# A change to a kernel

A Trainium2 kernel in raw Bass. Each change is traced through the code before it is run; then its result is given, and at the end why.

## The inputs

From the reference program:

~~~python
D_MODEL = 1024
BATCH = 1
SEQ = 512
DEPTH = 1
N_HEADS = 8
HEAD_DIM = 64
ATTN_WIDTH = N_HEADS * HEAD_DIM
IDX_HEADS = 4
IDX_DIM = 64
TOPK_MAX = 256
Q_BLOCK = 128
POOL_WINDOWS = (2, 4, 8, 16)
POOL_GROUPS = 4
POOL_GROUP_DIM = 128
POOL_WIDTH = POOL_GROUPS * POOL_GROUP_DIM
D_FF = 2816
CONV_WIDTH = 3
EPS = 1e-6
N_MOD = 6
IN_SIZES = (ATTN_WIDTH, ATTN_WIDTH, ATTN_WIDTH,
            IDX_HEADS * IDX_DIM, IDX_DIM, IDX_HEADS,
            POOL_WIDTH,
            D_MODEL, D_MODEL)
IN_TOTAL = sum(IN_SIZES)
kernel_name = "hybrid_dsa_pool_convffn_block"
_drawn_inputs = setup_inputs
def setup_inputs(seed: int = 0) -> dict:
    key = jax.random.key(seed)
    ks = jax.random.split(key, 20)
    f = jnp.float32
    D = D_MODEL
    nrm = lambda k, shape, fan: jax.random.normal(k, shape, f) * (fan ** -0.5)
    return {
        "x": jax.random.normal(ks[0], (BATCH, SEQ, D), f),
        "c": jax.random.normal(ks[1], (BATCH, D), f),
        "w_ada": nrm(ks[2], (DEPTH, D, N_MOD * D), D) * 0.5,
        "b_ada": jax.random.normal(ks[3], (DEPTH, N_MOD * D), f) * 0.02,
        "norm1_g": 1.0 + 0.05 * jax.random.normal(ks[4], (DEPTH, D), f),
        "w_in": nrm(ks[5], (DEPTH, D, IN_TOTAL), D),
        "q_norm_g": 1.0 + 0.05 * jax.random.normal(ks[6], (DEPTH, HEAD_DIM), f),
        "k_norm_g": 1.0 + 0.05 * jax.random.normal(ks[7], (DEPTH, HEAD_DIM), f),
        "w_attn_br": nrm(ks[8], (DEPTH, ATTN_WIDTH, D), ATTN_WIDTH),
        "w_pool_grp": nrm(ks[9], (DEPTH, POOL_GROUPS, POOL_GROUP_DIM, POOL_GROUP_DIM), POOL_GROUP_DIM),
        "pool_scale": 1.0 + 0.1 * jax.random.normal(ks[10], (DEPTH, POOL_WIDTH), f),
        "w_pool_br": nrm(ks[11], (DEPTH, POOL_WIDTH, D), POOL_WIDTH),
        "w_out": nrm(ks[12], (DEPTH, D, D), D),
        "norm2_g": 1.0 + 0.05 * jax.random.normal(ks[13], (DEPTH, D), f),
        "w_up": nrm(ks[14], (DEPTH, D, 2 * D_FF), D),
        "conv_w": nrm(ks[15], (DEPTH, CONV_WIDTH, 2 * D_FF), CONV_WIDTH),
        "conv_b": jax.random.normal(ks[16], (DEPTH, 2 * D_FF), f) * 0.02,
        "w_down": nrm(ks[17], (DEPTH, D_FF, D), D_FF),
    }
def setup_inputs(seed=0):
    import zlib
    import numpy as np
    out = dict(_drawn_inputs(seed))
    spreads = {}
    factors = {'norm1_g': 3.005,
     'q_norm_g': 8.0,
     'k_norm_g': 8.0,
     'pool_scale': 3.569,
     'norm2_g': 3.736,
     'conv_b': 8.0}
    for name, (base, spread) in spreads.items():
        noise = np.random.default_rng([zlib.crc32(name.encode()), seed]).standard_normal(out[name].shape)
        drawn = base * np.exp(spread * noise) if base else spread * noise
        out[name] = __import__('jax').numpy.asarray(drawn.astype(out[name].dtype))
    for name, factor in factors.items():
        out[name] = (out[name] * factor).astype(out[name].dtype)
    return out
~~~

## The kernel

This version passes the check below. Parts that the changes do not touch are left out, as marked.

~~~python
from contextlib import ExitStack
import concourse.bass as bass
from concourse import mybir
F32 = mybir.dt.float32
F32R = mybir.dt.float32r
ALU = mybir.AluOpType
ACT = mybir.ActivationFunctionType
AX_X = mybir.AxisListType.X
P = 128
S, D, FF = 512, 1024, 2816
H, HD = 8, 64
IH = 4
# ... lines 13 to 15 left out
NT = S // P
KD = D // P
# ... lines 18 to 22 left out
C_Q, C_K, C_V, C_QI, C_KI = 0, 512, 1024, 1536, 1792
C_U = C_KI + HD + IH
C_GA, C_GP = C_U + 512, C_U + 512 + D
V_ADA, V_NORM1, V_NORM2, V_POOL, V_Q, V_K, V_END = 0, 48, 56, 64, 68, 69, 70
# ... lines 27 to 30 left out
NSTAGE = 3
NRING = 3
NBANK = 3
# ... lines 34 to 38 left out
STEPS = NT * H
SLOTS = STEPS + 5
ORDER = (0, 3, 1, 2)
FILLERS = tuple((kind, m + n) for kind, m in (("gp", 2), ("pb", 0), ("gp", 4), ("pb", 2), ("gp", 6), ("pb", 4),
                                              ("pb", 6), ("ga", 0), ("ga", 2)) for n in range(2))
MC, WC = 480, NT * 2 * H
# ... lines 45 to 50 left out
FIRST_AT = (512, 640, 768, 0, 128, 256, 384)
FIRST_BANK = (3, 4, 0, 1, 2, 5, 6)
# ... lines 53 to 58 stand in the diff
    return range(IH * (n - 1), IH * n) if n else ()
def step_of(t):
    pair, r = divmod(t, 2 * NT)
    return 2 * pair + r % 2, ORDER[r // 2]
# ... lines 63 to 68 stand in the diff
    "u": ("in", C_U, KD, "act", 2), "k": ("in", C_K, KD, "act", 2),
    "gp": ("in", C_GP, KD, "act", 2), "ga": ("in", C_GA, KD, "act", 2), "pb": ("pb", 0, KA, "dve", 4),
    "ab": ("ab", 0, KA, "dve", 4),
}
class Schedule:
    def __init__(self):
        self.items = []
        self.last_use = []
        self.open = {}
        self.units = []
        self.item_of = []
        self.unit = {}
        self.chunk = {}
        self.bank = []
# ... lines 83 to 85 left out
        self.before = []
# ... lines 87 to 91 left out
    def house(self, home=None):
        if home is None:
            home = ("ring", self.ringed % NRING)
            self.ringed += 1
        self.home.append(home)
    def split(self, item, part, name=None, home=None):
        self.units.append((self.items[item][4] - self.items[item][3], part, P))
        self.house(home)
        self.item_of.append(item)
        self.last_use[item] = ("unit", len(self.units))
# ... lines 102 to 115 stand in the diff
    def values(self):
        for k0 in range(0, KD, 4):
            item = self.stage("in", (C_V,), k0, k0 + 4, NT)
            for part in range(2):
                self.units.append((2, part, S))
# ... lines 121 to 126 left out
    def block_rows(self, w, k0, k1, half, home=None):
# ... lines 128 to 134 left out
    def opens(self, name, drain, at=None):
        n = len(self.chunk)
        if at is None:
            banks = NBANK - 1 if name in FILLERS else NBANK
            at = self.ring = (self.ring + 1) % banks
        self.before.append(max((k for k in range(n) if self.bank[k] == at), default=None))
        self.bank.append(at)
        self.chunk[name] = n
        self.drains.append(drain)
    def product(self, kind, m):
# ... lines 145 to 151 left out
        w, c0, nk, drain, together = SOURCES[kind]
# ... lines 153 to 173 left out
    for half in range(2):
        for k0 in range(0, KD, 4):
# ... lines 176 to 184 left out
    for half in range(2):
        for k0 in range(0, KF, 4):
# ... lines 187 to 190 left out
def build_layer(nc, x, c, w_ada, b_ada, norm1_g, w_in, q_norm_g, k_norm_g, w_attn_br, w_pool_grp, pool_scale,
                w_pool_br, w_out, norm2_g, w_up, conv_w, conv_b, w_down, out):
    sch = schedule()
    drained_count = []
    so_far = {"act": 0, "dve": 0}
    for who in sch.drains:
        so_far[who] += 1
        drained_count.append((who, so_far[who]))
    ada = w_ada[0].rearrange("(k p) n -> p k n", p=P)
    weights = {
# ... lines 201 to 207 left out
    with ExitStack() as ctx:
        at = [nc.sbuf_base + (-nc.sbuf_base) % 32]
        def place(name, shape, dt, where=None):
            size = 4
            for n in shape[1:]:
                size *= n
            if where is None:
                where = at[0]
                at[0] += size + (-size) % 32
            return nc.alloc_sbuf_tensor_at(name, shape, dt, offset=where)
# ... lines 218 to 221 left out
        ident = place("ident", [P, P], F32)
        ones = place("ones", [P, P], F32)
        vec = place("vec", [P, V_END], F32)
        conv = place("conv", [P, (TAPS + 1) * 2 * KF], F32)
        csil = place("csil", [P, KD], F32)
        qgain = place("qgain", [P, 1], F32)
        mod = place("mod", [P, 6 * KD], F32)
        gs = place("gs", [P, 2, KD], F32)
        invn = place("invn", [P, PAD], F32)
        stat = place("stat", [P, 3, NT * 2 * H], F32)
        tstat = place("tstat", [P, 4, NT], F32)
# ... lines 233 to 240 left out
        hT_at = at[0]
# ... lines 242 to 245 left out
        def arena(name, shape, dt, kb):
            return place(name, shape, dt, base + int(kb * K1))
        xT = arena("xT", [P, KD, S], F32, 0)
        rows = arena("rows", [P, 3, P], F32, 48)
# ... lines 250 to 259 stand in the diff
        kraw = arena("kraw", [P, KA, S], F32, 24)
        sq = [[arena(f"sq{part}_{n}", [P, S], F32, ((84, 86, 28, 30), (84, 86, 93, 95))[part][n]) for n in range(KA)]
# ... lines 262 to 275 left out
        wsum = [[arena(f"wsum{g}_{n}", [P, PAD + S], F32, (68.125, 16)[g] + 2.0625 * n) for n in range(2)]
                for g in range(2)]
        pmean = [arena(f"pmean{n}", [P, S], F32, 72.25 + 2 * n) for n in range(2)]
# ... lines 279 to 285 stand in the diff
        eps = arena("eps", [P, 1], F32, 107)
        halves = arena("halves", [P, 32], F32, 107.0625)
        gate_row = arena("gate_row", [P, D], F32, 97)
# ... lines 289 to 306 left out
        banks = [ctx.enter_context(nc.psum_tensor(f"bank{n}", [P, S], F32)) for n in range(8)]
# ... lines 308 to 314 stand in the diff
        def accumulator(j):
            return {3: macc_rows, 4: macc_gain}.get(j, macc)
        def column_bank(j):
            return {3: PT[0], 4: OB}[j]
        def sem(name):
            return ctx.enter_context(nc.semaphore(name))
# ... lines 321 to 324 left out
        wgrp_in = sem("wgrp_in")
# ... lines 326 to 332 stand in the diff
        consts = sem("consts")
# ... lines 334 to 337 left out
        drained = {"act": sem("drained_act"), "dve": sem("drained_dve")}
        act_step = sem("act_step")
        dve_step = sem("dve_step")
        rows_t = sem("rows_t")
        c_in = sem("c_in")
        c_t = sem("c_t")
        c_kept = sem("c_kept")
        x_square = sem("x_square")
        c_silu = sem("c_silu")
# ... lines 347 to 352 stand in the diff
        first_ok = sem("first_ok")
        sums_ok = sem("sums_ok")
        mod_sum = sem("mod_sum")
        first_mod = sem("first_mod")
        row_ok = sem("row_ok")
        col_ok = sem("col_ok")
# ... lines 359 to 397 left out
        pt_ok = sem("pt_ok")
        pv_ok = sem("pv_ok")
        head_hi = sem("head_hi")
        head_lo = sem("head_lo")
# ... lines 402 to 425 left out
        class Progress:
            def __init__(self, eng, step):
                self.eng, self.step, self.n, self.last = eng, step, {}, None
            def did(self, ins, signal=None):
                signal = self.step if signal is None else signal
                self.n[id(signal)] = self.n.get(id(signal), 0) + 1
                ins.then_inc(signal, 1)
                self.last = (signal, self.n[id(signal)])
                return self.last
            def settle(self, mark=None):
                signal, n = mark or self.last
                self.eng.wait_ge(signal, n)
        def bank(name):
            return banks[sch.bank[sch.chunk[name]]]
        def await_chunk(eng, name):
            if name not in FIRST:
                eng.wait_ge(used, sch.unit[name] + 1)
            elif name == FIRST[-1]:
                eng.wait_ge(used, KD)
            else:
                eng.wait_ge(first_ok, FIRST.index(name) + 1)
        def await_drained(eng, name):
            who, n = drained_count[sch.chunk[name]]
            eng.wait_ge(drained[who], n)
        def await_bank(eng, name):
            before = sch.before[sch.chunk[name]]
            if before is not None:
                who, n = drained_count[before]
                eng.wait_ge(drained[who], n)
# ... lines 455 to 459 left out
        def await_item(eng, n):
            eng.wait_ge(stage_in[n % NSTAGE], landed[n])
        def unit_source(n):
# ... lines 463 to 466 left out
            slot = stage[:, item % NSTAGE, :]
# ... lines 468 to 473 left out
            wide = sch.items[item][5] * P
            return slot[:, 0:nk * wide].rearrange("p (k n) -> p k n", n=wide)[:, :, part * P:(part + 1) * P]
        def unit_split(n, part):
            nk, _, columns = sch.units[n]
            kind, at_home = sch.home[n]
            slot = wsplit[:, at_home, part, :] if kind == "ring" else own[at_home][:, part, :]
# ... lines 480 to 484 left out
        def _(sp):
            def load_item(n):
                item = sch.items[n]
                if n >= NSTAGE:
                    sp.wait_ge(low, sch.last_use[n - NSTAGE][1])
                slot = stage[:, n % NSTAGE, :]
# ... lines 491 to 498 stand in the diff
                        sp.dma_start(slot[:, part * WU:(part + 1) * WU].rearrange("p (k n) -> p k n", n=P),
                                     weights[w][:, k0:k1, c0:c0 + P]).then_inc(stage_in[n % NSTAGE], 16)
                    return
                c0, = columns
                wide = chunks * P
# ... lines 504 to 514 stand in the diff
                             ).then_inc(ada_last_in[q], 16)
            for t in range(NT):
                sp.dma_start(xtok[:, t, :], x[0, t * P:(t + 1) * P, :]).then_inc(x_in[t], 16)
            def load_taps():
                taps = conv_w[0].rearrange("j (m p) -> (j m) p", p=P)
                sp.dma_start(rows[:, 1, :], taps[0:P, :]).then_inc(taps_in, 16)
                sp.dma_start(rows[0:TAPS * 2 * KF - P, 2, :], taps[P:TAPS * 2 * KF, :]).then_inc(taps_in, 16)
                sp.dma_start(rows[TAPS * 2 * KF - P:(TAPS + 1) * 2 * KF - P, 2, :],
# ... lines 523 to 535 stand in the diff
                    sp.dma_start(gate_row[:, :], b_ada[0:1, 5 * D:6 * D].to_broadcast([P, D])).then_inc(gate_in, 16)
# ... lines 537 to 545 stand in the diff
                half, t = divmod(n, NT)
                sp.wait_ge(out_ok, n + 1)
                sp.dma_start(out[0, t * P:(t + 1) * P, half * S:(half + 1) * S], ost[:, t, :]).then_inc(stored[t], 16)
            for t in range(NT):
                sp.wait_ge(stored[t], 32)
        @block.gpsimd
        def _(pool):
            pool.memset(ident[:, :], 0.0).then_inc(consts, 1)
            pool.memset(cap[:, :], -TAKEN_BELOW).then_inc(consts, 1)
            pool.memset(halves[:, :], 0.0).then_inc(consts, 1)
            pool.memset(ones[:, :], 1.0).then_inc(consts, 1)
            pool.memset(eps[:, :], EPS).then_inc(consts, 1)
            pool.memset(cpad[:, :, :], 0.0).then_inc(consts, 1)
# ... lines 559 to 575 left out
            def low_parts(upto):
                while summed[0] < upto:
                    n = summed[0]
                    pool.wait_ge(high, n + 1)
                    if unit_before(n) is not None:
                        pool.wait_ge(used, unit_before(n) + 1)
                    pool.tensor_tensor(unit_split(n, 1), unit_source(n), unit_split(n, 0).bitcast(F32),
                                       ALU.subtract).then_inc(low, 1)
                    summed[0] += 1
            adds = [0]
            def window_sums(g):
                pool.wait_ge(drained["act"], drained_count[sch.chunk["u", g]][1])
# ... lines 588 to 641 left out
        def _(act):
            me = Progress(act, act_step)
            made = [0]
            def high_parts(upto):
                while made[0] < min(upto, len(sch.units)):
                    n = made[0]
                    if sch.item_of[n] is None:
                        act.wait_ge(wgrp_in, 16)
                    else:
                        await_item(act, sch.item_of[n])
                    if unit_before(n) is not None:
                        act.wait_ge(used, unit_before(n) + 1)
                        act.wait_ge(low, unit_before(n) + 1)
                    me.did(act.activation(unit_split(n, 0), unit_source(n), ACT.Copy), high)
                    made[0] += 1
            def chunk(name):
                await_chunk(act, name)
# ... lines 659 to 668 stand in the diff
                me.settle()
            def token_roots(t0, t1):
                me.did(act.activation(tstat[:, 2, t0:t1], tstat[:, 0, t0:t1], ACT.Sqrt, bias=eps[:, 0:1],
                                      scale=1.0 / D), root_ok)
            token_squares(0)
            token_roots(0, 1)
# ... lines 675 to 712 stand in the diff
                me.did(act.activation(qiT[:, 0, m, :], bank(("qi", m))[:, :], ACT.Copy), part_hi)
            await_chunk(act, ("kw", 0))
            b = bank(("kw", 0))
            me.did(act.activation(wiT[0:IH, :], b[HD:HD + IH, :], ACT.Copy), wi_row)
# ... lines 717 to 743 left out
            def v_kept(t):
                if t == NT - 1:
                    act.wait_ge(used, sch.unit["v", KQ - 1] + 1)
                else:
                    act.wait_ge(v_done, t + 1)
                me.did(act.activation(vS[:, t, :, :], bank(("vt", t))[:, :].rearrange("p (h d) -> p h d", h=H),
                                      ACT.Copy), drained["act"])
# ... lines 751 to 836 left out
            def gate(n):
                chunk(("ga", n))
                if n == 0:
                    act.wait_ge(used, sch.unit["pb", KD - 1] + 1)
                if n >= 4:
                    act.wait_ge(m_ok, n - 3)
                me.did(act.activation(tga[:, n % 4, :], bank(("ga", n))[:, :], ACT.Tanh, scale=0.5), drained["act"])
# ... lines 844 to 850 stand in the diff
                        alibi_terms(t + 1)
                    h, i = step_of(t)
# ... lines 853 to 857 left out
                    me.did(act.activation(prob[:, t % 3, 0:n], logit[:, t % 2, 0:n], ACT.Exp,
# ... lines 859 to 869 stand in the diff
                        pool_gate(m)
# ... lines 871 to 874 left out
            def load_mid(n):
                if n == 0:
                    act.wait_ge(exp_ok, STEPS)
                if n == 1:
                    act.wait_ge(used, sch.unit["pb", KD - 1] + 1)
# ... lines 880 to 892 left out
            act.dma_start(gate_row[:, :], b_ada[0:1, 2 * D:3 * D].to_broadcast([P, D])).then_inc(gate_in, 16)
# ... lines 894 to 930 left out
            def h2_high(t, half):
                ks = slice(half * KD // 2, (half + 1) * KD // 2)
# ... lines 933 to 977 left out
        def _(dve):
            me = Progress(dve, dve_step)
            def copy_of(out_ap, in_ap):
# ... lines 981 to 987 stand in the diff
                dve.wait_ge(taps_t, 1)
                me.did(copy_of(conv[:, 0:P], OB[:, 0:P]))
                me.did(copy_of(conv[:, P:(TAPS + 1) * 2 * KF], OB[:, P:(TAPS + 1) * 2 * KF]), vecs)
            def mod_row_of(j, k):
# ... lines 992 to 1005 left out
                if k == 0:
                    if j == 2:
                        dve.wait_ge(used, sch.unit["mg", KA - 2] + 1)
# ... lines 1009 to 1038 left out
            def low_parts(upto):
                while lowered[0] < upto:
                    n = lowered[0]
                    dve.wait_ge(high, n + 1)
                    if unit_before(n) is not None:
                        dve.wait_ge(used, unit_before(n) + 1)
                    me.did(dve.tensor_tensor(unit_split(n, 1), unit_source(n), unit_split(n, 0).bitcast(F32),
# ... lines 1046 to 1077 stand in the diff
            def first_low(k):
                dve.wait_ge(h_hi, k + 1)
                me.did(dve.tensor_tensor(hT[:, 1, k, :], full1[:, k % 2, :], hT[:, 0, k, :].bitcast(F32),
                                         ALU.subtract), h_lo)
            dve.wait_ge(c_t, 1)
# ... lines 1083 to 1123 stand in the diff
            for m in range(2):
                dve.wait_ge(part_hi, m + 1)
                low_of(qiT[:, 1, m, :], bank(("qi", m))[:, :], qiT[:, 0, m, :], drained["dve"])
# ... lines 1127 to 1129 left out
            low_of(kiT[0:HD, 1, :], b[0:HD, :], kiT[0:HD, 0, :], drained["dve"])
            def query_low(n):
                dve.wait_ge(part_hi, 4 + n + 1)
                me.did(dve.scalar_tensor_tensor(out=qT[:, 1, n, :], in0=bank(("q", n))[:, :], scalar=qgain[:, 0:1],
                                                in1=qT[:, 0, n, :].bitcast(F32), op0=ALU.mult, op1=ALU.subtract),
                       drained["dve"])
# ... lines 1136 to 1326 left out
            def h2_low(t):
                for half in range(2):
                    ks = slice(half * KD // 2, (half + 1) * KD // 2)
# ... lines 1330 to 1381 left out
            for half in range(2):
                for t in range(NT):
                    if t == NT - 1:
                        done, waits = used, sch.unit["down", half, KF // 2 - 1] + 1
# ... lines 1386 to 1391 left out
        def _(pe):
# ... lines 1393 to 1417 left out
            def product(name, rhs):
                await_bank(pe, name)
                high_products(sch.unit[name], bank(name), rhs)
                low_products(sch.unit[name], bank(name), rhs)
            pe.wait_ge(consts, 13)
            pe.wait_ge(c_in, 16)
# ... lines 1424 to 1478 stand in the diff
            def first_products(k, made, part, a, names=FIRST, start=False, stop=False):
                pe.wait_ge(made, k + 1)
                pe.wait_ge((high, low)[a], k + 1)
# ... lines 1482 to 1509 stand in the diff
                first_products(KD - 1, h_hi, 0, 1, (name,), stop=True).then_inc(used if name == FIRST[-1] else first_ok, 1)
# ... lines 1511 to 1612 left out
            high_products(sch.unit["gp", 1], bank(("gp", 1)), hT)
# ... lines 1614 to 1620 stand in the diff
                        pe.wait_ge(k_lo, h // 2 + 1)
# ... lines 1622 to 1632 left out
                if 3 <= t < STEPS + 3:
# ... lines 1634 to 1637 left out
                    else:
                        pe.wait_ge(pt_ok, t - 4)
# ... lines 1640 to 1643 left out
                if filler(t) and t < STEPS + 3:
                    name, part = filler(t)
                    if part == "high":
# ... lines 1647 to 1668 stand in the diff
                for n in (m, m + 1):
# ... lines 1670 to 1757 left out
def kernel(**inputs):
# ... lines 1759 to 1764 left out
    for name in _INS:
        a = _np.ascontiguousarray(inputs[name])
        arrays[f"in_{name}_dram"] = a
        args.append(nc.dram_tensor(f"in_{name}_dram", a.shape, _mybir.dt.from_np(a.dtype), kind="ExternalInput").ap())
    for i, (shape, dtype) in enumerate(_OUTS):
        dt = _mybir.dt.from_np(_np.dtype(dtype))
        args.append(nc.dram_tensor(f"out_{i}_dram", shape, dt, kind="ExternalOutput").ap())
# ... lines 1772 to 1775 left out
~~~

## The check

Each version is built for the chip and then run in the instruction-level simulator with its race detector on. The run must end, and the outputs must be finite and agree with the reference within bounds. A version can fail by a data race, a semaphore race, a deadlock, NaN or inf, wrong values, a read of memory that it has not written, or a refusal by the build. The simulator fills memory that was never written with NaN and refuses most reads of bytes that still belong to an earlier tile.

## Change 1, to the kernel above

~~~diff
--- before.py
+++ after.py
@@ -53,6 +53,10 @@
 FIRST_COLUMNS = ((C_Q, 512, 0), (C_QI, 384, 512))
 KS = 896
 KQ = KD // 2
+WIDE = (1, 1, 1, 1, 2, 2)
+NQ = len(WIDE)
+AT = tuple(sum(WIDE[:q]) for q in range(NQ))
+SLICE_OF = tuple(q for q in range(NQ) for _ in range(WIDE[q]))
 THREE = ((0, 0), (0, 1), (1, 0))
 HALVES = (slice(0, S // 2), slice(S // 2, S))
 def index_steps(n):
@@ -63,6 +67,9 @@
 def finished(t):
     pair, r = divmod(t - 2 * NT - 4, 2 * NT)
     return pair if pair >= 0 and r == 0 else None
+def pair_products(t):
+    m, r = divmod(t - 2 * NT - 3, 2 * NT)
+    return m if m >= 0 and r == 0 else None
 def filler(t):
     return FILLERS[t // 2], "low" if t % 2 else "high"
 SOURCES = {
@@ -102,14 +109,13 @@
         if name is not None:
             self.unit[name] = len(self.units) - 1
     def first(self):
-        for q in range(KQ):
-            self.items.append(("first", "in", (C_Q, C_QI), 2 * q, 2 * q + 2, 1))
+        for k in range(KD):
+            self.items.append(("first", "in", (C_Q, C_QI), k, k + 1, 1))
             self.last_use.append(None)
-            for r in range(2):
-                self.units.append((1, r, KS))
-                self.house()
-                self.item_of.append(q)
-                self.last_use[q] = ("unit", len(self.units))
+            self.units.append((1, 0, KS))
+            self.house()
+            self.item_of.append(k)
+            self.last_use[k] = ("unit", len(self.units))
         for at, name in enumerate(FIRST):
             self.opens(name, "dve", FIRST_BANK[at])
         self.ring = NBANK - 1
@@ -250,10 +256,11 @@
         crow = arena("crow", [KD, P], F32, 49.5)
         junk = arena("junk", [P, 2, D], F32, 50)
         cpad = arena("cpad", [P, KD, 32], F32, 58)
-        xn = place("xn", [P, NT, D], F32, hT_at)
+        xn = arena("xn", [P, NT, D], F32, 62)
         full1 = arena("full1", [P, 2, S], F32, 80)
         rowsum = arena("rowsum", [P, S], F32, 84)
-        ada_first = [arena(f"ada_first{q}", [P, KD, S], F32, (16, 32, 62, 89)[q]) for q in range(KQ)]
+        ada_first = [arena(f"ada_first{q}", [P, KD, 2 * WIDE[q] * P], F32, (16, 32, 62, 89)[AT[q] // 2] + AT[q] % 2 * 8)
+                     for q in range(NQ)]
         qT = arena("qT", [P, 2, KA, S], F32R, 0)
         kT = arena("kT", [P, 2, KA, S], F32R, 16)
         vS = arena("vS", [P, NT, H, HD], F32, 32)
@@ -279,7 +286,7 @@
         pooled = [arena(f"pooled{n}", [P, 2, S], F32R, (103, 80)[n]) for n in range(2)]
         mix = arena("mix", [P, 2, KA, S], F32R, 48)
         ypool = arena("ypool", [P, KD, S], F32, 64)
-        pT = arena("pT", [P, 3, S], F32, 80)
+        pT = [arena(f"pT{e}", [P, NT, S], F32, (40, 80)[e]) for e in range(2)]
         logit = arena("logit", [P, 2, S], F32, 93)
         prob = arena("prob", [P, 3, S], F32, 97)
         macc = arena("macc", [P, D], F32, 103)
@@ -308,7 +315,6 @@
         SC, PT, OB = banks[3:5], banks[5:7], banks[7]
         HEADS = (OB, banks[2])
         SUMS = ((OB, OB), SC)
-        HALF_SUMS = (banks[6], OB)
         TURN = ((SC[1], PT[0]), (PT[1], OB))
         def gate_banks(n):
             return PT if n else (OB, banks[sch.bank[sch.chunk["wo", 1, 2]]])
@@ -326,7 +332,7 @@
         ada_row_in = [sem(f"ada_row_in{n}") for n in range(KD)]
         ada_mid_in = [sem(f"ada_mid_in{n}") for n in range(3)]
         ada_last_in = [sem(f"ada_last_in{q}") for q in range(KD // 2)]
-        ada_in = [[sem(f"ada_in{q}_{half}") for half in range(2)] for q in range(KQ)]
+        ada_in = [[sem(f"ada_in{q}_{half}") for half in range(2)] for q in range(NQ)]
         stage_in = [sem(f"stage_in{n}") for n in range(NSTAGE)]
         stored = [sem(f"stored{n}") for n in range(NT)]
         gate_in = sem("gate_in")
@@ -347,6 +353,9 @@
         c_pad = sem("c_pad")
         x_sum = sem("x_sum")
         x_t = sem("x_t")
+        vec_ok = sem("vec_ok")
+        last_t = sem("last_t")
+        last_kept = sem("last_kept")
         x_kept = [sem("x_kept_even"), sem("x_kept_odd")]
         xn_ok = sem("xn_ok")
         root_ok = sem("root_ok")
@@ -491,8 +500,8 @@
                 kind, w, columns, k0, k1, chunks = item
                 if kind == "first":
                     for c0, wide, c in FIRST_COLUMNS:
-                        sp.dma_start(slot[:, 0:2 * KS].rearrange("p (k n) -> p k n", n=KS)[:, :, c:c + wide],
-                                     weights[w][:, k0:k1, c0:c0 + wide]).then_inc(stage_in[n % NSTAGE], 16)
+                        sp.dma_start(slot[:, c:c + wide], weights[w][:, k0, c0:c0 + wide]
+                                     ).then_inc(stage_in[n % NSTAGE], 16)
                     return
                 if len(columns) == 2:
                     for part, c0 in enumerate(columns):
@@ -504,11 +513,20 @@
                 sp.dma_start(slot[:, 0:(k1 - k0) * wide].rearrange("p (k n) -> p k n", n=wide),
                              weights[w][:, k0:k1, c0:c0 + wide]).then_inc(stage_in[n % NSTAGE], 16)
             def load_first(q):
+                wide = WIDE[q] * P
+                if AT[q] == 4:
+                    sp.wait_ge(last_t, 1)
+                if WIDE[q] == 1:
+                    for j in range(2):
+                        c0 = j * D + AT[q] * P
+                        sp.dma_start(ada_first[q][:, :, j * P:(j + 1) * P], ada[:, :, c0:c0 + P]
+                                     ).then_inc(ada_in[q][0], 16)
+                    return
                 for half in range(2):
                     ks = slice(half * KQ, (half + 1) * KQ)
                     for j in range(2):
-                        c0 = j * D + 2 * q * P
-                        sp.dma_start(ada_first[q][:, ks, 2 * j * P:2 * (j + 1) * P], ada[:, ks, c0:c0 + 2 * P]
+                        c0 = j * D + AT[q] * P
+                        sp.dma_start(ada_first[q][:, ks, j * wide:(j + 1) * wide], ada[:, ks, c0:c0 + wide]
                                      ).then_inc(ada_in[q][half], 16)
             def load_last(q):
                 sp.dma_start(ada_last[q][:, :, :], ada[:, 2 * q:2 * q + 2, 5 * D:6 * D]
@@ -523,13 +541,13 @@
                               conv_b[0].rearrange("(m p) -> m p", p=P)).then_inc(taps_in, 16)
             def load_row(k):
                 if k % 4 == 0:
-                    sp.wait_ge(sums_ok, k // 4 + 2)
+                    sp.wait_ge(sums_ok, SLICE_OF[k // 2 + 1] + 1)
                 sp.dma_start(ada_row[k][:, :], ada[:, k, 3 * D:4 * D]).then_inc(ada_row_in[k], 16)
             for n, item in enumerate(sch.items):
-                if n < KQ:
-                    load_first(n)
-                if n == KQ + 4:
-                    sp.wait_ge(sums_ok, KQ)
+                if n in AT:
+                    load_first(AT.index(n))
+                if n == KD + 4:
+                    sp.wait_ge(sums_ok, SLICE_OF[5] + 1)
                     sp.dma_start(wgrp[:, :, :], w_pool_grp[0].rearrange("g c d -> c g d")).then_inc(wgrp_in, 16)
                 if item[:3] == ("w", "up", (3 * P, FF + 3 * P)):
                     sp.wait_ge(x2_ok, 2 * NT)
@@ -537,9 +555,9 @@
                     for q in range(KD // 2):
                         load_last(q)
                 load_item(n)
-                if n == 0:
+                if n == 1:
                     load_taps()
-                if n == KQ - 1:
+                if n == KD - 1:
                     for k in range(KD):
                         load_row(k)
             for n in range(2 * NT):
@@ -659,10 +677,13 @@
                 high_parts(sch.unit[name] + 1 + NRING)
             act.dma_start(crow[:, :], c[0].rearrange("(k p) -> k p", p=P)).then_inc(c_in, 16)
             act.wait_ge(consts, 5)
-            me.did(act.activation(tstat[:, 2, 0:1], ones[:, 0:1], ACT.Sqrt))
+            me.did(act.activation(tstat[:, 2, 1:2], ones[:, 0:1], ACT.Silu))
             for r, src in ((V_ADA, b_ada), (V_NORM1, norm1_g), (V_NORM2, norm2_g), (V_POOL, pool_scale)):
                 v = src[0].rearrange("(k p) -> k p", p=P)
                 act.dma_start(rows[r:r + v.shape[0], 0, :], v).then_inc(rows_in, 16)
+            act.wait_ge(c_kept, 1)
+            me.did(act.activation(csil[:, :], csil[:, :], ACT.Silu), c_silu)
+            me.did(act.activation(tstat[:, 2, 0:1], ones[:, 0:1], ACT.Sqrt))
             def token_squares(t):
                 act.wait_ge(x_in[t], 16)
                 me.did(act.activation(junk[:, 0, :], xtok[:, t, :], ACT.Square, accum_out=tstat[:, 0, t:t + 1]), x_sum)
@@ -675,38 +696,35 @@
             for r, src in ((V_Q, q_norm_g), (V_K, k_norm_g)):
                 act.dma_start(rows[r:r + 1, 0, :].rearrange("p (a d) -> p a d", a=2),
                               src.unsqueeze(1).to_broadcast([1, 2, HD])).then_inc(rows_in, 16)
+            act.wait_ge(x_square, 1)
+            token_roots(1, 2)
             token_squares(2)
-            act.wait_ge(x_square, 1)
-            token_roots(1, 3)
+            token_roots(2, 3)
             token_squares(3)
             token_roots(3, 4)
-            act.wait_ge(c_kept, 1)
-            me.did(act.activation(csil[:, :], csil[:, :], ACT.Silu), c_silu)
             def x_copy(k):
                 me.did(act.activation(xT[:, k, :], banks[k][:, :], ACT.Copy), x_kept[0])
             def h_high(k):
                 act.wait_ge(n_ok, k + 1)
                 me.did(act.activation(hT[:, 0, k, :], full1[:, k % 2, :], ACT.Copy), h_hi)
-            def half_row(r):
-                act.wait_ge(sums_ok, r + 1)
-                me.did(act.activation(rowsum[:, r * 2 * P:(r + 1) * 2 * P], HALF_SUMS[r][:, 0:2 * P], ACT.Copy), row_ok)
+            def row_sum(q):
+                n = 2 * WIDE[q] * P
+                act.wait_ge(sums_ok, q + 1)
+                me.did(act.activation(rowsum[:, 0:n], OB[:, 0:n], ACT.Copy), row_ok)
             act.wait_ge(x_t, NT)
+            x_copy(4)
+            row_sum(0)
+            x_copy(2)
+            high_parts(1)
             x_copy(6)
-            x_copy(2)
-            half_row(0)
-            x_copy(4)
-            high_parts(1)
             h_high(0)
-            half_row(1)
-            high_parts(2)
-            h_high(1)
-            for q in range(1, KQ):
-                act.wait_ge(sums_ok, q + 2)
-                me.did(act.activation(rowsum[:, :], OB[:, :], ACT.Copy), row_ok)
-                high_parts(2 * q + 1)
-                h_high(2 * q)
-                h_high(2 * q + 1)
-                high_parts(2 * q + 2)
+            act.wait_ge(last_t, 1)
+            me.did(act.activation(xT[:, KD - 1, :], OB[:, :], ACT.Copy), last_kept)
+            for q in range(1, NQ):
+                row_sum(q)
+                for k in range(AT[q], AT[q] + WIDE[q]):
+                    high_parts(k + 1)
+                    h_high(k)
             high_parts(KD + 1)
             for m in range(2):
                 await_chunk(act, ("qi", m))
@@ -844,7 +862,7 @@
             for t in range(SLOTS):
                 if finished(t) is not None:
                     m = finished(t)
-                    act.wait_ge(pv_ok, 2 * NT * (m + 1))
+                    act.wait_ge(pv_ok, 2 * (m + 1))
                     me.did(act.activation(qT[:, 0, m, :], HEADS[m % 2][:, :], ACT.Copy), head_hi)
                 if t < STEPS:
                     if t + 1 < STEPS:
@@ -859,11 +877,13 @@
                                           bias=sbias[:, t:t + 1], scale=stat[:, 2, r:r + 1],
                                           accum_out=ssum[:, t:t + 1]), exp_ok)
                 if 3 <= t < STEPS + 3:
-                    n = (step_of(t - 3)[1] + 1) * P
+                    h, i = step_of(t - 3)
                     act.wait_ge(prob_t, t - 2)
-                    if t >= 6:
-                        act.wait_ge(pv_ok, t - 5)
-                    me.did(act.activation(pT[:, (t - 3) % 3, 0:n], PT[(t - 3) % 2][:, 0:n], ACT.Copy), pt_ok)
+                    if h >= 2:
+                        act.wait_ge(pv_ok, 2 * (h // 2))
+                    me.did(act.activation(pT[h % 2][:, 0:i + 1, i * P:(i + 1) * P],
+                                          PT[(t - 3) % 2][:, 0:(i + 1) * P].rearrange("p (j n) -> p j n", n=P),
+                                          ACT.Copy), pt_ok)
                 if t and filler(t - 1)[1] == "low":
                     kind, m = filler(t - 1)[0]
                     if kind == "gp":
@@ -981,7 +1001,7 @@
                 return dve.tensor_copy(out_ap, in_ap)
             def vectors():
                 dve.wait_ge(rows_t, 1)
-                me.did(copy_of(vec[:, :], banks[2][:, 0:V_END]))
+                me.did(copy_of(vec[:, :], OB[:, 0:V_END]), vec_ok)
                 me.settle()
                 me.did(dve.tensor_scalar(qgain[:, :], vec[:, V_Q:V_Q + 1], HD ** -0.5, None, ALU.mult))
             def tap_vectors():
@@ -1046,32 +1066,23 @@
                                              ALU.subtract), low)
                     lowered[0] += 1
             def first_vectors(q):
-                ks, rows_at = slice(2 * q, 2 * q + 2), slice(KD + 2 * q, KD + 2 * q + 2)
-                dve.wait_ge(col_ok, q + 2)
-                me.did(dve.tensor_tensor(mod[:, ks], OB[:, MC:MC + 2], vec[:, V_ADA + 2 * q:V_ADA + 2 * q + 2],
-                                         ALU.add))
-                me.did(dve.tensor_tensor(mod[:, rows_at], OB[:, MC + 2:MC + 4],
-                                         vec[:, V_ADA + KD + 2 * q:V_ADA + KD + 2 * q + 2], ALU.add), first_mod)
+                k0, n = AT[q], WIDE[q]
+                dve.wait_ge(col_ok, q + 1)
+                me.did(dve.tensor_tensor(mod[:, k0:k0 + n], OB[:, MC:MC + n], vec[:, V_ADA + k0:V_ADA + k0 + n], ALU.add))
+                me.did(dve.tensor_tensor(mod[:, KD + k0:KD + k0 + n], OB[:, MC + n:MC + 2 * n],
+                                         vec[:, V_ADA + KD + k0:V_ADA + KD + k0 + n], ALU.add), first_mod)
                 me.settle()
-                me.did(dve.scalar_tensor_tensor(out=gs[:, 0, ks], in0=mod[:, rows_at], scalar=1.0,
-                                                in1=vec[:, V_NORM1 + 2 * q:V_NORM1 + 2 * q + 2],
+                me.did(dve.scalar_tensor_tensor(out=gs[:, 0, k0:k0 + n], in0=mod[:, KD + k0:KD + k0 + n], scalar=1.0,
+                                                in1=vec[:, V_NORM1 + k0:V_NORM1 + k0 + n],
                                                 op0=ALU.add, op1=ALU.mult))
-                me.settle()
-            def half_vectors(r):
-                at = HALF_SUMS[r]
-                dve.wait_ge(col_ok, r + 1)
-                me.did(dve.tensor_tensor(mod[:, r:r + 1], at[:, MC:MC + 1], vec[:, V_ADA + r:V_ADA + r + 1], ALU.add))
-                me.did(dve.tensor_tensor(mod[:, KD + r:KD + r + 1], at[:, MC + 1:MC + 2],
-                                         vec[:, V_ADA + KD + r:V_ADA + KD + r + 1], ALU.add), first_mod)
-                me.settle()
-                me.did(dve.scalar_tensor_tensor(out=gs[:, 0, r:r + 1], in0=mod[:, KD + r:KD + r + 1], scalar=1.0,
-                                                in1=vec[:, V_NORM1 + r:V_NORM1 + r + 1], op0=ALU.add, op1=ALU.mult))
                 me.settle()
             def first_full(k):
                 if k >= 2:
                     dve.wait_ge(h_lo, k - 1)
                 if k % 2 == 0 and k:
-                    dve.wait_ge(x_kept[0], (0, 2, 3, 1)[k // 2])
+                    dve.wait_ge(x_kept[0], (0, 2, 1, 3)[k // 2])
+                if k == KD - 1:
+                    dve.wait_ge(last_kept, 1)
                 source = xT[:, k, :] if k else banks[0][:, :]
                 me.did(dve.tensor_scalar(full1[:, k % 2, :], source, gs[:, 0, k:k + 1], mod[:, k:k + 1],
                                          ALU.mult, ALU.add), n_ok)
@@ -1083,41 +1094,39 @@
             me.did(copy_of(csil[:, :], banks[2][:, 0:KD]), c_kept)
             dve.wait_ge(consts, 13)
             me.did(dve.reciprocal(invn[:, :], invn[:, :]))
+            dve.wait_ge(c_silu, 1)
+            me.did(copy_of(cpad[:, :, 0], csil[:, :]), c_pad)
             dve.wait_ge(x_in[1], 16)
             me.did(dve.tensor_tensor_reduce(junk[:, 1, :], xtok[:, 1, :], xtok[:, 1, :], 1.0, 0.0, ALU.mult, ALU.add,
                                             tstat[:, 0, 1:2]), x_square)
             for t in range(NT):
-                dve.wait_ge(root_ok, (1, 2, 2, 3)[t])
+                dve.wait_ge(root_ok, t + 1)
                 me.did(dve.reciprocal(tstat[:, 3, t:t + 1], tstat[:, 2, t:t + 1]))
                 me.settle()
                 me.did(dve.tensor_scalar(xn[:, t, :], xtok[:, t, :], tstat[:, 3, t:t + 1], None, ALU.mult), xn_ok)
-            dve.wait_ge(c_silu, 1)
-            me.did(copy_of(cpad[:, :, 0], csil[:, :]), c_pad)
+                if t == 0:
+                    vectors()
             def x_copy(k):
                 me.did(copy_of(xT[:, k, :], banks[k][:, :]), x_kept[1])
             dve.wait_ge(x_t, NT)
-            x_copy(7)
             x_copy(3)
-            vectors()
+            first_vectors(0)
+            first_full(0)
             x_copy(5)
-            half_vectors(0)
-            first_full(0)
             x_copy(1)
             first_low(0)
             low_parts(1)
-            half_vectors(1)
-            first_full(1)
-            tap_vectors()
-            first_low(1)
-            low_parts(2)
-            for q in range(1, KQ):
+            for q in range(1, NQ):
                 first_vectors(q)
-                for k in (2 * q, 2 * q + 1):
+                ks = range(AT[q], AT[q] + WIDE[q])
+                for k in ks:
                     first_full(k)
-                for k in (2 * q, 2 * q + 1):
+                for k in ks:
                     first_low(k)
                     low_parts(k + 1)
-                for k in ((), (), (0, 1, 2, 3, 4), (5, 6, 7))[q]:
+                if AT[q] == 1:
+                    tap_vectors()
+                for k in {4: (0, 1, 2, 3, 4), 6: (5, 6, 7)}.get(AT[q], ()):
                     mod_row_of(3, k)
             def low_of(out_ap, full, hi, signal):
                 me.did(dve.tensor_tensor(out_ap, full, hi.bitcast(F32), ALU.subtract), signal)
@@ -1424,55 +1433,44 @@
             pe.transpose(banks[2][:, 0:KD], crow[:, :], ident[0:KD, 0:KD]).then_inc(c_t, 1)
             for _ in range(16):
                 pe.transpose(banks[7][:, 0:P], ident[:, :], ident[:, :])
-            pe.wait_ge(c_kept, 1)
-            for t in range(NT):
-                pe.wait_ge(xn_ok, t + 1)
-                for k in range(KD):
-                    mm = pe.transpose(banks[k][:, t * P:(t + 1) * P], xn[:, t, k * P:(k + 1) * P], ident[:, :])
-                mm.then_inc(x_t, 1)
-            def half_sums(r):
-                if r == 0:
-                    pe.wait_ge(c_pad, 1)
-                pe.wait_ge(x_kept[r], 1)
-                for half in range(2):
-                    pe.wait_ge(ada_in[0][half], 32)
-                    for g in range(KQ):
-                        k = half * KQ + g
-                        mm = pe.matmul(HALF_SUMS[r][32 * g:32 * (g + 1), 0:2 * P].rearrange("p (j n) -> p j n", j=2),
-                                       cpad[:, k, :],
-                                       ada_first[0][:, k, :].rearrange("p (j r n) -> p r j n", j=2, r=2)[:, r, :, :],
-                                       start=half == 0, stop=half == 1)
-                mm.then_inc(sums_ok, 1)
-            def half_columns(r):
-                pe.wait_ge(row_ok, r + 1)
-                for n in range(2):
-                    mm = pe.matmul(HALF_SUMS[r][:, MC + n:MC + n + 1],
-                                   rowsum[:, (2 * r + n) * P:(2 * r + n + 1) * P], ones[:, 0:1], start=True, stop=True)
-                mm.then_inc(col_ok, 1)
             def row_turn():
                 pe.wait_ge(rows_in, 16 * ROW_LOADS)
-                pe.wait_ge(x_kept[0], 2)
-                pe.transpose(banks[2][:, 0:V_END], rows[0:V_END, 0, :], ident[0:V_END, 0:V_END]).then_inc(rows_t, 1)
+                pe.transpose(OB[:, 0:V_END], rows[0:V_END, 0, :], ident[0:V_END, 0:V_END]).then_inc(rows_t, 1)
             def tap_turn():
                 pe.wait_ge(taps_in, 16 * TAP_LOADS)
                 pe.wait_ge(first_mod, 2)
                 pe.transpose(OB[:, 0:P], rows[:, 1, :], ident[:, :])
                 left = (TAPS + 1) * 2 * KF - P
                 pe.transpose(OB[:, P:P + left], rows[0:left, 2, :], ident[0:left, 0:left]).then_inc(taps_t, 1)
+            def last_turn():
+                pe.wait_ge(first_mod, 1)
+                for t in range(NT):
+                    mm = pe.transpose(OB[:, t * P:(t + 1) * P], xn[:, t, (KD - 1) * P:KD * P], ident[:, :])
+                mm.then_inc(last_t, 1)
             def first_sums(q):
-                pe.wait_ge(first_mod, q + 1)
+                n = 2 * WIDE[q] * P
+                if q == 0:
+                    pe.wait_ge(c_pad, 1)
+                    pe.wait_ge(vec_ok, 1)
+                else:
+                    pe.wait_ge(first_mod, q)
                 if q == 1:
+                    pe.wait_ge(last_kept, 1)
+                if q == 2:
                     pe.wait_ge(vecs, 1)
                 for half in range(2):
-                    pe.wait_ge(ada_in[q][half], 32)
+                    if WIDE[q] > 1:
+                        pe.wait_ge(ada_in[q][half], 32)
+                    elif half == 0:
+                        pe.wait_ge(ada_in[q][0], 32)
                     for g in range(KQ):
                         k = half * KQ + g
-                        mm = pe.matmul(OB[32 * g:32 * (g + 1), :], cpad[:, k, :], ada_first[q][:, k, :],
+                        mm = pe.matmul(OB[32 * g:32 * (g + 1), 0:n], cpad[:, k, :], ada_first[q][:, k, :],
                                        start=half == 0, stop=half == 1)
                 mm.then_inc(sums_ok, 1)
             def first_columns(q):
-                pe.wait_ge(row_ok, q + 2)
-                for n in range(4):
+                pe.wait_ge(row_ok, q + 1)
+                for n in range(2 * WIDE[q]):
                     mm = pe.matmul(OB[:, MC + n:MC + n + 1], rowsum[:, n * P:(n + 1) * P], ones[:, 0:1],
                                    start=True, stop=True)
                 mm.then_inc(col_ok, 1)
@@ -1482,28 +1480,40 @@
                 for name in names:
                     at = FIRST_AT[FIRST.index(name)]
                     if start and name == ("q", 0):
-                        pe.wait_ge(x_kept[1], 4)
+                        pe.wait_ge(x_kept[1], 3)
                     mm = pe.matmul(bank(name)[:, :], unit_split(k, a)[:, 0, at:at + P], hT[:, part, k, :],
                                    start=start, stop=stop)
                 return mm
-            half_sums(0)
             row_turn()
-            half_sums(1)
-            half_columns(0)
-            for n in range(2):
-                pe.wait_ge(x_kept[n], 3)
+            pe.wait_ge(c_kept, 1)
+            for t in range(NT):
+                pe.wait_ge(xn_ok, t + 1)
+                if t == NT - 1:
+                    first_sums(0)
+                for k in range(KD - 1):
+                    mm = pe.transpose(banks[k][:, t * P:(t + 1) * P], xn[:, t, k * P:(k + 1) * P], ident[:, :])
+                mm.then_inc(x_t, 1)
+            first_columns(0)
+            last_turn()
+            pe.wait_ge(x_kept[0], 3)
+            pe.wait_ge(x_kept[1], 2)
             for k in range(KD - 1):
+                q, after = SLICE_OF[k], SLICE_OF[k + 1]
+                if k and WIDE[q] == 1:
+                    first_sums(after)
                 first_products(k, h_hi, 0, 0, EARLY, start=k == 0)
                 if k == 0:
-                    half_columns(1)
-                if k % 2:
-                    first_columns(k // 2 + 1)
+                    first_sums(after)
+                elif after != q:
+                    first_columns(after)
                 first_products(k, h_lo, 1, 0)
                 if k == 0:
+                    first_columns(after)
+                if k == 1:
                     tap_turn()
                 first_products(k, h_hi, 0, 1).then_inc(used, 1)
-                if k % 2 == 0 and k < KD - 2:
-                    first_sums(k // 2 + 1)
+                if WIDE[q] == 2 and k == AT[q] and q + 1 < NQ:
+                    first_sums(q + 1)
             for name in FIRST:
                 first_products(KD - 1, h_hi, 0, 0, (name,))
                 first_products(KD - 1, h_lo, 1, 0, (name,))
@@ -1614,7 +1624,22 @@
             k_turn(2)
             k_turn(3)
             low_products(sch.unit["gp", 1], bank(("gp", 1)), hT)
+            def head_products(m):
+                pe.wait_ge(pt_ok, 2 * NT * (m + 1))
+                if m == 1:
+                    who, n = drained_count[max(k for k in range(sch.chunk[FILLERS[0]]) if sch.bank[k] == 2)]
+                    pe.wait_ge(drained[who], n)
+                if m >= 2:
+                    pe.wait_ge(head_lo, m - 1)
+                for j in range(NT):
+                    for e in range(2):
+                        mm = pe.matmul(HEADS[m % 2][e * HD:(e + 1) * HD, j * P:], vS[:, j, 2 * m + e, :],
+                                       pT[e][:, j, j * P:], start=j == 0, stop=j == NT - 1)
+                        if j == NT - 1:
+                            mm.then_inc(pv_ok, 1)
             for t in range(SLOTS - 1):
+                if pair_products(t) is not None:
+                    head_products(pair_products(t))
                 if t < STEPS and t % 2 == 0:
                     h, i = step_of(t)
                     if t % (2 * NT) == 0:
@@ -1647,22 +1672,6 @@
                         await_bank(pe, name)
                     (high_products if part == "high" else low_products)(
                         sch.unit[name], bank(name), mix if name[0] == "pb" else hT)
-                if t % 2 and 5 <= t < STEPS + 4:
-                    h, i = step_of(t - 5)
-                    m = h // 2
-                    pe.wait_ge(pt_ok, t - 3)
-                    if t - 5 == 2 * NT:
-                        who, n = drained_count[max(k for k in range(sch.chunk[FILLERS[0]]) if sch.bank[k] == 2)]
-                        pe.wait_ge(drained[who], n)
-                    if (t - 5) % (2 * NT) == 0 and m >= 2:
-                        pe.wait_ge(head_lo, m - 1)
-                    for j in range(i + 1):
-                        for e in range(2):
-                            mm = pe.matmul(HEADS[m % 2][e * HD:(e + 1) * HD, i * P:(i + 1) * P],
-                                           vS[:, j, h + e, :], pT[:, (t - 5 + e) % 3, j * P:(j + 1) * P],
-                                           start=j == 0, stop=j == i)
-                            if j == i:
-                                mm.then_inc(pv_ok, 1)
             low_products(sch.unit[FILLERS[-1]], bank(FILLERS[-1]), hT)
             pe.wait_ge(head_lo, KA)
             for m in range(0, KD, 2):
~~~

### Trace

1. Hunks in diff order.
 - Constants: `WIDE=(1,1,1,1,2,2)`, NQ=6, AT=(0,1,2,3,4,6), SLICE_OF=(0,1,2,3,4,4,5,5); `pair_products` is new.
 - `first()`: eight one-k items with one unit each, replacing four items of two units.
 - Arena: `xn` moves to 62; `ada_first` becomes six slices; `pT` becomes two [P,4,512] tiles at 40 and 80; HALF_SUMS goes.
 - Semaphores: `ada_in` resized; `vec_ok`, `last_t`, `last_kept` added.
 - SP: item load shape, `load_first`, `load_row` waits, wgrp wait, place of `load_taps`.
 - ACT: Silu moved up, roots split, `row_sum`, last x copy through OB; in the slots, `pv_ok` counts and the pT copy.
 - DVE: `vectors` from OB, `first_vectors` per slice, `tap_vectors` moved to AT[q]==1.
 - PE: `row_turn`, `last_turn`, `first_sums`, `first_columns`, a new first loop, `head_products`.

2. Does the SP side keep its buffers safe? The slices sit at 16, 24, 32, 40 (8 KiB each), 62..78 and 89..105 (8·512·4 = 16 KiB each). `load_row(0)` waits sums_ok 2, which means slices 0 and 1 (16..32) are consumed. `load_row(4)` waits SLICE_OF[3]+1=4, so 32..48 is consumed. wgrp waits 5, so slice 4 is consumed. Slice 4 overlaps `xn` (62..78), and `sp.wait_ge(last_t, 1)` follows the final PE read of xn. A first item still has two DMAs of 16, and it writes 896 columns. The `unit_source` lines are left out. This closes, as far as printed.

3. Start-up on PE: c is transposed to bank 2, then OB is warmed, then `row_turn` waits rows_in. ACT issues the last row DMAs after `act.wait_ge(c_kept, 1)` and token 0. c_kept needs only c_t, which precedes `row_turn`, so there is no cycle. DVE `vectors()` waits rows_t and signals vec_ok, and `first_sums(0)` waits for it before writing OB. cpad is written after c_silu and consts 13, and c_pad is waited on. root_ok now rises four times, against waits of t+1 = 1..4. This closes.

4. Slice 0: `first_sums(0)` writes OB[32g.., 0:256] and raises sums_ok to 1. ACT `row_sum(0)` raises row_ok to 1. `first_columns(0)` writes columns 480 and 481. DVE `first_vectors(0)` reads them and raises first_mod to 1. `last_turn` waits for first_mod 1, then overwrites OB. ACT copies OB to xT[7] and raises last_kept. PE's wait for x_kept[0]≥3 is met by copies 4, 2, 6. x_kept[1]≥2 is met by 3 and 5, and the third (copy 1) releases ("q",0). DVE makes copies 5 and 1 after `first_full(0)`, which needs only first_mod's own operands. No cycle.

5. PE loop, k=0: q=0, after=1. High products run once h_hi is 1. Then `first_sums(1)` waits first_mod 1 and last_kept 1, both reachable, giving sums_ok 2. After h_lo 1, `first_columns(1)` waits row_ok 2 and gives col_ok 2. The low product raises used to 1. `if k == 1: tap_turn()` does not fire, so the taps have not been turned at this point.

6. PE loop, k=1: q=SLICE_OF[1]=1, after=2, and WIDE[1]==1. The first statement of the iteration, `if k and WIDE[q] == 1: first_sums(after)`, calls `first_sums(2)`. Inside it, `pe.wait_ge(first_mod, 2)` can be met. Next, `if q == 2: pe.wait_ge(vecs, 1)` comes before any matmul. Who raises vecs? The printed increment is the last copy of `tap_vectors`, which follows `dve.wait_ge(taps_t, 1)`. taps_t is raised by the second transpose of `tap_turn`. That call sits later in this same iteration, after both the high and h_lo products. PE executes its waits in program order, so it stops at vecs before reaching the call.

7. Could another increment of vecs save it? `vectors()` is printed complete and signals vec_ok, with an unsignalled-by-name qgain operation. The early DVE and ACT sequences are printed and contain none. Some Pool lines are left out. However, this semaphore exists to show that DVE has finished reading the taps from OB, and in the before version the same wait came at `first_sums(1)`, after a `tap_turn()` at k=0. With the slices renumbered, the call moved to k=1 while the guard landed on the sums issued at the head of k=1. An increment elsewhere would defeat the guard, and no printed line makes one.

8. The other engines at that moment: DVE in its q=1 trip does `first_vectors(1)`, `first_full(1)`, `first_low(1)` (h_hi 2 from ACT) and `low_parts(2)`. Then `if AT[q] == 1: tap_vectors()` waits taps_t. ACT goes on to `row_sum(2)`, waiting sums_ok 3, which PE never raises. SP stops at the load_item(5) wait low≥3. PE waits for DVE and DVE waits for PE, on every schedule.

9. Does the wait perhaps protect nothing, so that its order might not matter? `tap_turn` writes OB columns 0:176, and `first_columns(2)` would use 480 and 481. The tap write would therefore not spoil slice 2, but the wait is executed regardless.

10. The attention hunk, briefly. `pair_products` fires at t=11, 19, 27, 35, and `range(SLOTS - 1)` reaches 35. At t=11, pt_ok 8 needs ACT slots 3..10, whose transposes PE issued by slot 10. ACT slot 11 writes step 8 (h=2) after pv_ok 2; slot 12 `finished` also waits 2; the last pair waits 8 at t=36. The copy fills j≤i, and the matmul reads queries from j*P on, which is exactly the filled part. The two e halves lie in different quadrants, so by the Trainium skill's PSUM page their start flags do not clear each other's bits. m=1 waits for bank 2's drain, and m≥2 waits head_lo. What else lives at 40..48 and 86..88 is left out in part. No fault found here.

11. Weighing: the early phase up to k=0 runs, and the data paths traced there are ordered. At k=1 the cycle is PE (vecs, before tap_turn) → DVE (taps_t) → PE. It does not depend on timing and comes long before any attention slot. The forecast is that the kernel never ends, with PE held at the vecs wait.

Verdict before the run: it deadlocks (chance of passing: 3 in 100).

### Result

The version deadlocked.

~~~text
DeadlockException: Deadlock detected!
simulate(): machine quiescent with 14 timeline(s) still parked — deadlock:
  Core 0: DVE waits for PE, PE waits for DVE.
  Core 0: DVE is stuck at I-2182 (TensorCopy, kernel.py:1001): taps_t (Sem102) is 0 and must be >= 1. PE I-3593 (Matmult, kernel.py:1444) would add 1, but comes 29 instructions after I-3560, where PE is stuck.
  Core 0: PE is stuck at I-3560 (EventSemaphore, just before kernel.py:1468): vecs (Sem144) is 0 and must be >= 1. DVE I-2183 (TensorCopy, kernel.py:1001) would add 1, but comes 1 instruction after I-2182, where D
~~~

## Trying a fix

Step 6 found it: `vecs` is 0 for PE at I-3560, `taps_t` is 0 for DVE at I-2182, and PE's I-3593 comes 29 instructions later. The message is cut at DVE's place. The guard belongs on slice 3, the first sums after `tap_turn`.

~~~diff
--- before.py
+++ after.py
@@ -1457,5 +1457,5 @@
                 if q == 1:
                     pe.wait_ge(last_kept, 1)
-                if q == 2:
+                if q == 3:
                     pe.wait_ge(vecs, 1)
                 for half in range(2):
~~~

Slice 2 can now sum before the taps turn. `tap_turn` follows row_ok 3 and writes columns 0:176, leaving 480 and 481 intact. DVE reads those only after `tap_vectors`, and `first_sums(3)` waits for vecs before overwriting the taps. Counts for slices 3 to 5 close too. The remaining risk is a fault in the attention hunk that the deadlock hid, above all `pT` at 40 and 86 beside left-out tiles. Chance of passing: 85 in 100.

The patched version passed the check.

The run confirms that moving the guard to slice 3 ends the deadlock, and the check found no second fault behind it in the simulator; the patched version was not run on a chip. The patch cures the fault and gives up no part of the change. The forecast's "`pT` at 40 and 86" is wrong: the tiles start at `(40, 80)[e]`, and 86 to 88 is only the end of the second. Its worry there rested on left-out lines.

## Why change 1 failed

The rule comes from the code: an engine must issue its own instruction on which a count depends before it waits for that count. Before the change, `tap_turn` ran in the k=0 trip, ahead of `first_sums(1)`, which held the vecs guard. The patch restores that order with the guard on slice 3.

A chip would hang too, because neither engine reaches the increment that the other awaits. The Trainium skill's page on hangs names unsatisfiable semaphore waits as a cause.

The trace in hindsight. The forecast before the run was right. Step 6 decided it, and step 8 closed the cycle from the DVE side.

Step 4 says that `first_full(0)` "needs only first_mod's own operands". It also reads `banks[0]` and the `gs` column that DVE makes after it raises first_mod. DVE has both by then, so there is still no cycle.

Step 6 has one slip: "The first statement of the iteration" is really `q, after = SLICE_OF[k], SLICE_OF[k + 1]`. The `first_sums` line follows it, and the cycle is unaffected.

Step 9 holds, but its reason is incomplete. `first_sums(2)` also writes OB columns 0:256, which overlap the taps' 0:176. What makes that safe once the guard has moved is `first_columns(2)`, whose wait for `row_ok` 3 precedes `tap_turn`.

The result bears out step 7: the increment of vecs that the message names comes from `tap_vectors`. Steps 2 and 10 rested partly on left-out lines. The failing run ended before the attention slots of step 10; the patched version ran through them and passed.

To carry over. When a change renumbers loop slices, or moves a call that holds a semaphore guard or one on which the guard depends, replay each engine's stream for every trip that the change alters. Confirm that every wait comes after the same engine's own instruction on which the awaited increment depends.
